# A change to a kernel

A Trainium2 kernel in Tile for eight cores. Each change is traced through the code before it is run; then its result is given, and at the end why.

## The inputs

From the reference program:

~~~python
D_MODEL = 1024
BATCH = 1
SEQ = 256
DEPTH = 2
HGRN_HEADS = 8
HGRN_EXPAND = 128
HGRN_VDIM = 128
HGRN_KEY_WIDTH = HGRN_HEADS * HGRN_EXPAND
HGRN_VAL_WIDTH = HGRN_HEADS * HGRN_VDIM
HGRN_SCALE = HGRN_EXPAND ** -0.5
CHUNK = 64
F_MIN = 1e-6
CONV_CH = D_MODEL
CONV_K = 3
D_FF = 2816
N_EXPERTS = 8
TOP_K = 2
EPS = 1e-6
N_DENSE = (DEPTH + 1) // 2
N_MOE = DEPTH // 2
IN_SPLITS = (HGRN_KEY_WIDTH, HGRN_KEY_WIDTH, HGRN_VAL_WIDTH, HGRN_VAL_WIDTH,
             CONV_CH, CONV_CH, CONV_CH, D_MODEL, D_MODEL)
IN_WIDTH = sum(IN_SPLITS)
kernel_name = "hgrn2_shortconv_gated_merge_moe"
_drawn_inputs = setup_float32
def setup_float32(seed: int = 0) -> dict:
    key = jax.random.key(0)
    ks = jax.random.split(key, 20)
    nrm = lambda k, shape, fan_in: jax.random.normal(k, shape, jnp.float32) * (fan_in ** -0.5)
    gain = lambda k, shape: 1.0 + 0.05 * jax.random.normal(k, shape, jnp.float32)
    return {
        "x": jax.random.normal(ks[0], (BATCH, SEQ, D_MODEL), jnp.float32),
        "w_in": nrm(ks[1], (DEPTH, D_MODEL, IN_WIDTH), D_MODEL),
        "lower_bounds": 0.1 * jax.random.normal(ks[2], (DEPTH, HGRN_KEY_WIDTH), jnp.float32),
        "hgrn_norm_w": gain(ks[3], (DEPTH, HGRN_VDIM)),
        "conv_w": nrm(ks[4], (DEPTH, CONV_K, CONV_CH), CONV_K),
        "w_proj_hgrn": nrm(ks[5], (DEPTH, HGRN_VAL_WIDTH, D_MODEL), HGRN_VAL_WIDTH),
        "w_proj_conv": nrm(ks[6], (DEPTH, CONV_CH, D_MODEL), CONV_CH),
        "w_out": nrm(ks[7], (DEPTH, D_MODEL, D_MODEL), D_MODEL),
        "norm_mix": gain(ks[8], (DEPTH, D_MODEL)),
        "norm_ffn": gain(ks[9], (DEPTH, D_MODEL)),
        "dense_w1": nrm(ks[10], (N_DENSE, D_MODEL, D_FF), D_MODEL),
        "dense_w3": nrm(ks[11], (N_DENSE, D_MODEL, D_FF), D_MODEL),
        "dense_w2": nrm(ks[12], (N_DENSE, D_FF, D_MODEL), D_FF),
        "router_w": nrm(ks[13], (N_MOE, D_MODEL, N_EXPERTS), D_MODEL),
        "expert_w1": nrm(ks[14], (N_MOE, N_EXPERTS, D_MODEL, D_FF), D_MODEL),
        "expert_w3": nrm(ks[15], (N_MOE, N_EXPERTS, D_MODEL, D_FF), D_MODEL),
        "expert_w2": nrm(ks[16], (N_MOE, N_EXPERTS, D_FF, D_MODEL), D_FF),
        "final_norm": gain(ks[17], (D_MODEL,)),
    }
def setup_float32(seed=0):
    import zlib
    import numpy as np
    out = dict(_drawn_inputs(seed))
    spreads = {}
    factors = {'lower_bounds': 4.987}
    for name, (base, spread) in spreads.items():
        noise = np.random.default_rng([zlib.crc32(name.encode()), seed]).standard_normal(out[name].shape)
        drawn = base * np.exp(spread * noise) if base else spread * noise
        out[name] = __import__('jax').numpy.asarray(drawn.astype(out[name].dtype))
    for name, factor in factors.items():
        out[name] = (out[name] * factor).astype(out[name].dtype)
    return out
def setup_inputs():
    return {k: jnp.asarray(v).astype(jnp.bfloat16) for k, v in setup_float32(0).items()}
~~~

## The kernel

This version passes the check below. Parts that the changes do not touch are left out, as marked.

~~~python
import math
import numpy as np
import concourse.bass as bass
from concourse import mybir
BF = mybir.dt.bfloat16
F32 = mybir.dt.float32
H = mybir.dt.float16
AF = mybir.ActivationFunctionType
ALU = mybir.AluOpType
GROUPS = [list(range(8))]
T = 256
EPS = 1e-6
SCALE = 128 ** -0.5
EMAX = 1e17
# ... lines 15 to 17 left out
def input_shard_spec():
    c = ("core_a", "core_b", "hbm")
    return {
        "lower_bounds": (None, c),
        "conv_w": (None, None, c),
# ... lines 23 to 28 left out
        "dense_w2": (None, c, None),
        "expert_w1": (None, c, None, None),
        "expert_w3": (None, c, None, None),
        "expert_w2": (None, c, None, None),
# ... lines 33 to 53 left out
def kernel(tc, ins, outs):
# ... lines 55 to 66 left out
    ctx = [
        tc.sbuf_pool(name="const", bufs=1),
        tc.sbuf_pool(name="wts", bufs=1),
        tc.sbuf_pool(name="act", bufs=1),
        tc.psum_pool(name="psum", bufs=8),
    ]
    cp, wp, ap, pp = [c.__enter__() for c in ctx]
    def ps(shape, dtype=F32):
        return pp.tile(shape, dtype, name="ps", tag="ps")
    def big(name, dtype=H, shape=(128, 8, 256)):
        return ap.tile(list(shape), dtype, name=name, tag="b4", bufs=3)
    def t1(name, dtype=F32):
        return ap.tile([128, 256], dtype, name=name, tag="t1", bufs=8)
    xt = big("xt", BF, (128, 2, 1024))
    xsrc = ins["x"][0].rearrange("(k p) c -> p k c", p=128)
    cst = cp.tile([64, 128], BF, name="cst")
    nc.vector.memset(cst[:], 0.0)
    cc_ = cp.tile([128, NC_], H, name="cc_")
# ... lines 85 to 100 stand in the diff
    def wtile():
        return wp.tile([128, 2048], BF, name="w", tag="w", bufs=NRING)
    def q_mixer(l):
        wv = ins["w_in"][l].rearrange("(k p) (g c) -> p k g c", p=128, g=9)
        srcs = {g: wv[:, :, g, bass.ds(pid * 128, 128)] for g in range(9)}
# ... lines 106 to 120 stand in the diff
            for k0, n in ((0, 4), (4, 4)):
                def go(nm=nm, src=src, k0=k0, n=n):
                    t = wtile()
# ... lines 124 to 140 stand in the diff
            for n in ("expert_w1", "expert_w3"):
                def go(j=j, n=n):
# ... lines 143 to 155 stand in the diff
    q_mixer(1)
    q_experts()
    def behind(i, *gates, kind=None):
        for g in gates:
            tc.add_manual_dep(i.ins, g.ins.name,
# ... lines 161 to 176 stand in the diff
    nc.sync.dma_start(out=ohh[:], in_=cdram[bass.ds(pid, 1), 0:8].to_broadcast([128, 8]))
    fwb = cp.tile([128, 128], BF, name="fwb")
# ... lines 179 to 185 stand in the diff
    dmask = cc_[0:64, O_DM:O_DM + 256].rearrange("p (c s) -> p c s", c=4)
    idb = cp.tile([128, 128], BF, name="idb")
    nc.vector.tensor_copy(idb[:], idh)
# ... lines 189 to 196 stand in the diff
    onef = cp.tile([128, 128], F32, name="onef")
    nc.vector.memset(onef[:], 1.0)
    onesb = cp.tile([128, 128], BF, name="onesb")
    nc.vector.memset(onesb[:], 1.0)
    epsb = cp.tile([128, 1], F32, name="epsb")
    nc.vector.memset(epsb[:], EPS)
    lnsc = cp.tile([128, 1], F32, name="lnsc")
    nc.vector.memset(lnsc[:], math.log(SCALE))
    kk = cp.tile([128, 4, 8, 64], BF, name="kk")
    nc.gpsimd.memset(kk[:], 0.0)
    vp = cp.tile([128, 258], H, name="vp")
    nc.gpsimd.memset(vp[:, 0:2], 0.0)
    hT0 = big("hT0")
    ssq = ap.tile([128, 2], F32, name="ssq")
    junk = big("junk", BF, (128, 2, 1024))
    for tb in range(2):
        nc.scalar.activation(junk[:, tb], xt[:, tb], AF.Square, accum_out=ssq[:, tb:tb + 1])
    pts = []
    for h in range(2):
        pt = ps([128, 4, 256], BF)
        for tb in range(2):
            for k in range(4):
                nc.tensor.transpose(pt[:, k, tb * 128:(tb + 1) * 128],
                                    xt[:, tb, (h * 4 + k) * 128:(h * 4 + k + 1) * 128], idb[:])
        pts.append(pt)
# ... lines 222 to 242 stand in the diff
        behind(nc.vector.tensor_sub(lbd[:], lbb[:, 0], lbb[:, 1]), gate)
        nc.vector.tensor_scalar_min(lbd[:], lbd[:], 80.0)
        nc.scalar.activation(lbd[:], lbd[:], AF.Exp)
        nc.scalar.activation(lbd[:], lbd[:], AF.Ln, bias=1.0)
        nc.scalar.activation(lb_b[:], lbd[:], AF.Exp, scale=-1.0)
# ... lines 248 to 254 stand in the diff
            d = cp.tile([128, 128], H, name=f"cdg{l}{j}")
            nc.gpsimd.tensor_scalar_mul(d[:], idh, cw[:, 42 + 3 * l + j:43 + 3 * l + j])
            cdiag[l, j] = d
    conv_diags(0)
    RW = 148
    class Exchange:
        def __init__(self, *names):
            self.buf = {n: ap.tile([128, 8, RW if n[0] == "x" else 128], F32, name=n, tag="rx_" + n, bufs=1) for n in names}
            self.names = names
            self.cm = tc.collective(replica_groups=GROUPS, shared_outs=[b[:] for b in self.buf.values()], sems=len(names))
            self.c = self.cm.__enter__()
        def send(self, name, src, w, **pattern):
            g = self.buf[name][:, :, 0:w]
            sem = self.c.sems[self.names.index(name)]
            n = self.c.remote_dma_broadcast_einops(g, src, remote_sem=sem, **pattern)
            self.c.wait_inc(sem, n, acquire=[self.buf[name][:]])
            return g
        def ag(self, name, src, w):
            return self.send(name, src, w, repeat="R p f -> S p R f")
        def a2a(self, name, src, w):
            return self.send(name, src, w, rearrange="R p S f -> S p R f")
        def close(self):
            self.cm.__exit__(None, None, None)
# ... lines 278 to 302 stand in the diff
        nc.vector.tensor_scalar_mul(m[:, 0:128].bitcast(H), x_own[:], cw[:, wcol:wcol + 1])
        xsq = ap.tile([128, 256], BF, name="xsq")
# ... lines 305 to 319 stand in the diff
        def tproj(g):
            p = ps([128, 2, 128])
            for tb in range(2):
                for k in range(8):
                    nc.tensor.matmul(p[:, tb], lhsT=hT[:, k, tb * 128:(tb + 1) * 128], rhs=wt[l, g][:, k, :],
                                     start=(tb == 0 and k == 0), stop=(tb == 1 and k == 7))
            return p
        two = lambda t: t[:].rearrange("p (b s) -> p b s", b=2)
        c48 = lambda t: t[:].rearrange("p (c b s) -> p c b s", c=4, s=8)
        pf = tproj(1)
# ... lines 330 to 335 stand in the diff
        nc.scalar.activation(Lf[:], ef[:], AF.Ln, bias=1.0)
        sgf = ap.tile([128, 2, 128], F32, name="sgf")
        logf = ap.tile([128, 2, 128], F32, name="logf")
        if l == 0:
            nc.vector.tensor_scalar(logf[:], Lf[:], -1.0, math.log(1e-6), ALU.mult, ALU.max)
            nc.scalar.activation(sgf[:], Lf[:], AF.Exp, scale=-1.0)
        else:
            nc.scalar.activation(sgf[:], Lf[:], AF.Exp, scale=-1.0)
            ff = ap.tile([128, 2, 128], F32, name="ff", tag="t1", bufs=8)
            nc.vector.tensor_mul(ff[:], sgf[:], omlb_b[:].unsqueeze(1).to_broadcast([128, 2, 128]))
            nc.vector.tensor_add(ff[:], ff[:], lb_b[:].unsqueeze(1).to_broadcast([128, 2, 128]))
            nc.vector.tensor_scalar_max(ff[:], ff[:], 1e-6)
            nc.scalar.activation(logf[:], ff[:], AF.Ln)
        lh = ap.tile([128, 2, 128], H, name="lh")
# ... lines 350 to 359 stand in the diff
        pE = ps([128, 2, 256])
        for i, part in enumerate((lh, ll)):
            for tb in range(2):
                nc.tensor.matmul(pE[:, tb, 0:128 + 2 * NE], lhsT=part[:, tb], rhs=Eh,
                                 start=(i == 0 and tb == 0), stop=(i == 1 and tb == 1))
        kt = ap.tile([128, 2, 128], H, name="kt")
        nc.vector.tensor_scalar(kt[:], sgf[:], -1.0, 1.0, ALU.mult, ALU.add)
        if l == 1:
            nc.vector.tensor_mul(kt[:], kt[:], omlb_h[:].unsqueeze(1).to_broadcast([128, 2, 128]))
# ... lines 369 to 374 stand in the diff
        el = ap.tile([128, 4], F32, name="el")
        nc.vector.tensor_scalar_min(eq[:], eq[:], EMAX)
        nc.scalar.activation(eN[:], pE[:, :, 0:128], AF.Exp, scale=-1.0)
        nc.scalar.activation(eq[:], eq[:], AF.Ln, bias=1.0)
        nc.scalar.activation(ge[:].rearrange("p (b c) n -> p b (c n)", b=2), pE[:, :, 128:128 + 2 * NE], AF.Exp)
        nc.scalar.activation(eq[:], eq[:], AF.Exp, scale=-1.0)
        gate_e = nc.scalar.activation(eP[:], pE[:, :, 0:128], AF.Exp, bias=lnsc[:])
        nc.scalar.activation(el[:].rearrange("p (b c) -> p b c", b=2),
                             pE[:, :, 128:128 + 2 * NE].rearrange("p b (c n) -> p b c n", c=2)[:, :, :, 52], AF.Exp)
        kd = ap.tile([128, 256], BF, name="kd")
        qd = ap.tile([128, 256], BF, name="qd")
        q1 = ap.tile([128, 256], BF, name="q1")
        kS = ap.tile([128, 256], BF, name="kS")
        qs = ap.tile([128, 256], BF, name="qs")
        nc.vector.tensor_mul(two(kd), eN[:], pkt[:])
# ... lines 390 to 399 stand in the diff
            eng.tensor_mul(kk[:, :, i, 0:8 * i].rearrange("p c (j s) -> p c j s", s=8), kd4[:, :, 0:i, :],
                           ge[:, :, OFF[i]:OFF[i] + i].unsqueeze(3).to_broadcast([128, 4, i, 8]))
        for i in (1, 2):
            block_keys(nc.gpsimd, i)
        nc.gpsimd.tensor_mul(c48(kS), c48(kd), gbc(44))
        for i in (7, 6):
            block_keys(nc.vector, i)
        nc.vector.tensor_mul(two(qd), eP[:], pqt[:])
        nc.vector.tensor_mul(c48(q1), c48(qd), gbc(28))
# ... lines 409 to 451 stand in the diff
        Sf = ap.tile([128, 2, 128], F32, name="Sf")
        Sb = ap.tile([128, 3, 128], H, name="Sb")
        nc.scalar.copy(Sf[:, 0], pD[:, 0])
# ... lines 455 to 460 stand in the diff
                             start=(c == 0), stop=False)
        for c in range(4):
            nc.tensor.matmul(pO[:, c * 64:(c + 1) * 64], lhsT=V[:, c, :], rhs=scA[:, c, :],
                             start=False, stop=False)
        ut = t1("ut")
        nc.vector.tensor_mul(ut[:], pu[:], r2[:])
        nc.vector.tensor_mul(vp[:, 2:258], ut[:], pb[:])
# ... lines 468 to 488 stand in the diff
        o2 = ap.tile([128, 256], BF, name="o2")
# ... lines 490 to 495 stand in the diff
        nc.vector.tensor_mul(on[:], pO[:], sgw[:])
        om = ap.tile([128, 128], F32, name="om")
# ... lines 498 to 503 stand in the diff
            nc.vector.tensor_mul(zm[:, i * 256:(i + 1) * 256], p[:], rb[:])
        nc.scalar.activation(zm[:], zm[:], AF.Exp, scale=-1.0)
        nc.vector.tensor_scalar_min(zm[:], zm[:], EMAX)
        nc.scalar.activation(zm[:], zm[:], AF.Ln, bias=1.0)
        nc.scalar.activation(zm[:], zm[:], AF.Exp, scale=-1.0)
        pyb = mm8(wt[l, "w_proj_conv"], ccg)
# ... lines 510 to 531 stand in the diff
        n = 128 if fb < 2 else 96
        pab = []
        for nm in ("dense_w1", "dense_w3"):
            p = ps([128, 256])
            for k in range(8):
                nc.tensor.matmul(p[0:n], lhsT=wt[nm, k][:, fb * 128:fb * 128 + n], rhs=hT[:, k, 0:256],
                                 start=(k == 0), stop=(k == 7))
            pab.append(p)
        if fb == 0:
            rb = bc_rstd(rs)
        za = t1("za")
        nc.vector.tensor_mul(za[0:n], pab[0][0:n], rb[0:n])
        sl = t1("sl")
        last = nc.scalar.activation(sl[0:n], za[0:n], AF.Silu)
        nc.vector.tensor_mul(gf[0:n, fb], sl[0:n], pab[1][0:n])
    exp_table(last)
    ys = ap.tile([128, 8, 128], F32, name="ys", tag="b4", bufs=3)
    for dp in range(4):
        p = ps([128, 2, 256])
        for i in range(2):
# ... lines 552 to 558 stand in the diff
            nc.scalar.copy(ysv, p[:])
        else:
# ... lines 561 to 566 stand in the diff
    yo = t1("yo")
    nc.vector.tensor_mul(yo[:], py[:], rb[:])
    nc.vector.tensor_add(x_own[:], x_own[:], yo[:])
    hT, ss, gate = send_x(ex, "xb", 53)
    ex.close()
    release(8, gate)
    ex = Exchange("ccg", "og", "mg", "xa", "yr", "xc")
    mixer(1, hT, ss, ex)
    MW = 148
# ... lines 576 to 605 stand in the diff
    xkf = xk.rearrange("p r (b c) -> p r b c", b=2)
    ls = ap.tile([128, 2, 9], F32, name="ls")
    gate = nc.vector.tensor_reduce(ls[:], xkf[:, :, :, 64:73].rearrange("p r b c -> p b c r"), mybir.AxisListType.X, ALU.add)
    release(40, gate)
    rt = ap.tile([128, 2], F32, name="rt")
    act_rstd(rt[:].unsqueeze(2), ls[:, :, 8:9], 1024)
    m8 = ap.tile([128, 2, 8], F32, name="m8")
    for tb in range(2):
        nc.vector.max(m8[:, tb], ls[:, tb, 0:8])
    lmul = ap.tile([128, 2, 8], F32, name="lmul")
    nc.vector.tensor_mul(lmul[:], ls[:, :, 0:8], oneh[:].unsqueeze(1).to_broadcast([128, 2, 8]))
    gw = ap.tile([128, 8, 2], F32, name="gw")
    lo = gw[:, 0]
    nc.vector.tensor_reduce(lo, lmul[:], mybir.AxisListType.X, ALU.add)
# ... lines 620 to 634 stand in the diff
    nc.tensor.matmul(ppos[:, 1:2], lhsT=trih, rhs=selh[:, 1:2], start=False, stop=False)
    nc.tensor.matmul(ppos[:, 2:3], lhsT=onesh[:], rhs=selh[:, 0:1], start=False, stop=False)
    nc.tensor.matmul(ppos[:, 2:3], lhsT=onesh[:], rhs=selh[:, 1:2], start=False, stop=True)
    pos = ap.tile([128, 4], F32, name="pos")
    nc.vector.tensor_copy(pos[:, 0:3], ppos[:, 0:3])
    cnt = ap.tile([128, 2], mybir.dt.int32, name="cnt")
    nc.vector.tensor_scalar_max(cnt[:, 0:1], pos[:, 2:3], 64.0)
    n1 = nc.tensor.value_load(cnt[0:1, 0:1], min_val=64, max_val=256)
    r1 = nc.tensor.shape_register(0)
    mv = nc.tensor.move_shape([r1], [[(1, n1)]])
# ... lines 645 to 666 stand in the diff
        pt = pab[fb % 3]
        for w_i, nm in enumerate(("expert_w1", "expert_w3")):
            for k in range(8):
                after_mv(nc.tensor.matmul(dyn(pt[:, w_i]), lhsT=wt[nm, j][:, k, s_i * 128:(s_i + 1) * 128],
                                          rhs=dyn(he[:, k]), start=(k == 0 and w_i == 0), stop=(k == 7 and w_i == 1)))
        sl = t1("sl")
        i = nc.scalar.activation(sl[:], pt[:, 0], AF.Silu)
        ges[fb] = ap.tile([128, 256], BF, name="ge_", tag="ge_", bufs=4)
        nc.vector.tensor_mul(ges[fb][:], sl[:], pt[:, 1])
        return i
    def down(fb):
        j, s_i = divmod(fb, 2)
        for d in range(8):
            after_mv(nc.tensor.matmul(dyn(acc[d // 2][:, d % 2]), lhsT=wt["expert_w2", j][:, s_i, d * 128:(d + 1) * 128],
                                      rhs=dyn(ges[fb][:]), start=(fb == 0 and d % 2 == 0), stop=(fb == 21 and d % 2 == 1)))
    LAG = 2
    for fb in range(22):
        last = up(fb)
        if fb == 1:
            acc += [zeroed() for _ in range(2)]
        if fb == 4:
            for tb in range(2):
                nc.vector.tensor_scalar(Sg[:, tb], iot, pos[:, tb:tb + 1], gw[:, 5, tb:tb + 1], ALU.is_equal, ALU.mult)
            pst = ps([128, 2, 256], H)
            for tb in range(2):
                for sb_ in range(2):
                    nc.tensor.transpose(pst[:, sb_, tb * 128:(tb + 1) * 128], Sg[:, tb, sb_ * 128:(sb_ + 1) * 128], idh)
            SgT = ap.tile([128, 2, 256], H, name="SgT")
            nc.vector.tensor_copy(SgT[:], pst[:])
        if fb >= LAG:
            down(fb - LAG)
    exp_table(last)
    for fb in range(22 - LAG, 22):
        down(fb)
    yT = big("yT")
    yb = big("yb", H, (128, 2, 1024))
    for i in range(4):
        if i % 2:
            nc.scalar.copy(yT[:, 2 * i:2 * i + 2], acc[i][:])
        else:
            nc.vector.tensor_copy(yT[:, 2 * i:2 * i + 2], acc[i][:])
        pyt = ps([128, 2, 256], H)
        for h in range(2):
            for sb_ in range(2):
                nc.tensor.transpose(pyt[:, sb_, h * 128:(h + 1) * 128], yT[:, 2 * i + h, sb_ * 128:(sb_ + 1) * 128], idh)
        if i % 2:
            nc.vector.tensor_copy(yb[:, :, i * 256:(i + 1) * 256], pyt[:])
        else:
            nc.scalar.copy(yb[:, :, i * 256:(i + 1) * 256], pyt[:])
    ys = ap.tile([128, 8, 128], F32, name="ys", tag="b4", bufs=3)
    for dp in range(4):
        p = ps([128, 2, 256])
# ... lines 719 to 731 stand in the diff
            nc.tensor.matmul(pfin[:, tb], lhsT=yr[:, r, tb * 128:(tb + 1) * 128], rhs=idh,
                             start=(r == 0 and tb == 0), stop=(r == 7 and tb == 1))
    fin = ap.tile([128, 2, 128], F32, name="fin")
    nc.vector.tensor_add(fin[:], x1t[:], pfin[:])
# ... lines 736 to 739 left out
    for tb in range(2):
        nc.scalar.activation(fsq[:, tb], fin[:, tb], AF.Square, accum_out=m2f[:, tb, 64:65])
    nc.vector.tensor_mul(msg2[:, :, 0:128], fin[:], fwb[:].unsqueeze(1).to_broadcast([128, 2, 128]))
    xf = ex.ag("xc", m2f[:].rearrange("p b c -> p (b c)"), 132)
    ex.close()
    xf4 = xf.bitcast(H).rearrange("p r (b c) -> p r b c", b=2)
    xff = xf.rearrange("p r (b c) -> p r b c", b=2)
    fs = ap.tile([128, 2, 1], F32, name="fs")
    nc.vector.tensor_reduce(fs[:], xff[:, :, :, 64:65].rearrange("p r b c -> p b c r"), mybir.AxisListType.X, ALU.add)
    rf = ap.tile([128, 2], F32, name="rf")
# ... lines 750 to 756 stand in the diff
~~~

## The check

Each version is built for the chip and then run in the instruction-level simulator with its race detector on. The run must end, and the outputs must be finite and agree with the reference within bounds. A version can fail by a data race, a semaphore race, a deadlock, NaN or inf, wrong values, a read of memory that it has not written, or a refusal by the build. The simulator fills memory that was never written with NaN and refuses most reads of bytes that still belong to an earlier tile. Tile gives a tile its slot at its first write; tiles of one tag take their slots in the order in which the code first writes them, while other ready work may be reordered; a deadlock over slots is found when the kernel is built.

## Change 1, to the kernel above

~~~diff
--- before.py
+++ after.py
@@ -85,16 +85,16 @@
     for tb in range(2):
         nc.scalar.dma_start(out=xt[:, tb], in_=xsrc[:, tb])
     nc.scalar.dma_start(out=cc_[:], in_=cdram[:])
-    nc.scalar.dma_start(out=cst[0:16, :], in_=ins["norm_mix"].rearrange("l (k p) -> (l k) p", p=128))
-    nc.scalar.dma_start(out=cst[40:42, :], in_=ins["hgrn_norm_w"][:, :])
-    nc.scalar.dma_start(out=cst[42:48, :], in_=ins["conv_w"].rearrange("l j c -> (l j) c"))
-    nc.scalar.dma_start(out=cst[48:50, :], in_=ins["lower_bounds"][:, :])
     nc.scalar.preload_act_table_set("natural_log_exp_and_others")
+    nc.sync.dma_start(out=cst[0:16, :], in_=ins["norm_mix"].rearrange("l (k p) -> (l k) p", p=128))
+    nc.sync.dma_start(out=cst[40:42, :], in_=ins["hgrn_norm_w"][:, :])
+    nc.sync.dma_start(out=cst[42:48, :], in_=ins["conv_w"].rearrange("l j c -> (l j) c"))
     pid = nc.sync.partition_id()
     xo_t = ap.tile([128, 2, 128], BF, name="xo_t")
+    cst2 = cp.tile([4, 128], BF, name="cst2")
     def own_loads():
-        nc.sync.dma_start(out=cst[50:52, :], in_=ins["norm_ffn"][:, bass.ds(pid * 128, 128)])
-        nc.sync.dma_start(out=cst[52:54, :], in_=ins["norm_mix"][:, bass.ds(pid * 128, 128)])
+        nc.sync.dma_start(out=cst2[0:2, :], in_=ins["norm_ffn"][:, bass.ds(pid * 128, 128)])
+        nc.sync.dma_start(out=cst2[2:4, :], in_=ins["norm_mix"][:, bass.ds(pid * 128, 128)])
         nc.sync.dma_start(out=xo_t[:], in_=xsrc[:, :, bass.ds(pid * 128, 128)])
     wt = {}
     queue = []
@@ -106,15 +106,14 @@
         for n in ("w_proj_conv", "w_proj_hgrn", "w_out"):
             srcs[n] = ins[n][l].rearrange("(k p) c -> p k c", p=128)
         for a, b in ((1, 0), (2, 6), (4, 5), (3, 7), (8, "w_proj_conv"), ("w_proj_hgrn", "w_out")):
-            def go(a=a, b=b):
-                t = wtile()
-                r = []
-                for i, n in enumerate((a, b)):
-                    v = t[:, i * 1024:(i + 1) * 1024].rearrange("p (k c) -> p k c", k=8)
-                    r.append(nc.sync.dma_start(out=v, in_=srcs[n]))
-                    wt[l, n] = v
-                return r
-            queue.append(go)
+            def go(a=a, b=b, t=[]):
+                t.append(wtile())
+                wt[l, a] = t[0][:, 0:1024].rearrange("p (k c) -> p k c", k=8)
+                return nc.sync.dma_start(out=wt[l, a], in_=srcs[a])
+            def go2(b=b, t=go.__defaults__[2]):
+                wt[l, b] = t[0][:, 1024:2048].rearrange("p (k c) -> p k c", k=8)
+                return nc.sync.dma_start(out=wt[l, b], in_=srcs[b])
+            queue.extend([go, go2])
     def q_dense():
         for nm in ("dense_w1", "dense_w3"):
             src = ins[nm][0].rearrange("(k p) c -> p k c", p=128)
@@ -124,17 +123,17 @@
                     v = t[:, 0:n * 352].rearrange("p (k c) -> p k c", k=n)
                     for k in range(n):
                         wt[nm, k0 + k] = v[:, k, :]
-                    return [nc.sync.dma_start(out=v, in_=src[:, k0:k0 + n])]
+                    return nc.sync.dma_start(out=v, in_=src[:, k0:k0 + n])
                 queue.append(go)
         def go_a():
             t = wtile()
             v = t[:].rearrange("p (k c) -> p k c", k=2)
             wt["dense_w2", 0], wt["dense_w2", 1] = v[:, 0], v[:, 1]
-            return [nc.sync.dma_start(out=v, in_=ins["dense_w2"][0, 0:256].rearrange("(k p) c -> p k c", p=128))]
+            return nc.sync.dma_start(out=v, in_=ins["dense_w2"][0, 0:256].rearrange("(k p) c -> p k c", p=128))
         def go_b():
             t = wtile()
             wt["dense_w2", 2] = t[:, 0:1024]
-            return [nc.sync.dma_start(out=t[0:96, 0:1024], in_=ins["dense_w2"][0, 256:352])]
+            return nc.sync.dma_start(out=t[0:96, 0:1024], in_=ins["dense_w2"][0, 256:352])
         queue.extend([go_a, go_b])
     def q_experts():
         for j in range(11):
@@ -143,13 +142,13 @@
                     t = wtile()
                     v = t[:].rearrange("p (k c) -> p k c", k=8)
                     wt[n, j] = v
-                    return [nc.sync.dma_start(out=v, in_=ins[n][0, 0].rearrange("(k p) c -> p k c", p=128)[:, :, j * 256:(j + 1) * 256])]
+                    return nc.sync.dma_start(out=v, in_=ins[n][0, 0].rearrange("(k p) c -> p k c", p=128)[:, :, j * 256:(j + 1) * 256])
                 queue.append(go)
             def go2(j=j):
                 t = wtile()
                 v = t[:].rearrange("p (k c) -> p k c", k=2)
                 wt["expert_w2", j] = v
-                return [nc.sync.dma_start(out=v, in_=ins["expert_w2"][0, 0, j * 256:(j + 1) * 256, :].rearrange("(k p) c -> p k c", p=128))]
+                return nc.sync.dma_start(out=v, in_=ins["expert_w2"][0, 0, j * 256:(j + 1) * 256, :].rearrange("(k p) c -> p k c", p=128))
             queue.append(go2)
     q_mixer(0)
     q_dense()
@@ -161,16 +160,23 @@
                               mybir.DependencyInfo(kind or mybir.DependencyClass.Sync, mybir.DependencyReason.DATA),
                               reason="order")
         return i
+    NOSYNC = mybir.DependencyClass.NoSync
     def exp_table(gate):
-        behind(nc.scalar.preload_act_table_set("natural_log_exp_and_others"), gate, kind=mybir.DependencyClass.NoSync)
+        behind(nc.scalar.preload_act_table_set("natural_log_exp_and_others"), gate, kind=NOSYNC)
+    def silu_table(gate):
+        behind(nc.scalar.preload_act_table_set("silu_and_others"), gate, kind=NOSYNC)
+    def keep_warm(n, prev):
+        t = ps([128, 512])
+        for _ in range(n):
+            behind(nc.tensor.matmul(t[:], lhsT=onesb[:], rhs=warm[:], start=True, stop=True), prev, kind=NOSYNC)
     def release(n, gate=None):
         for _ in range(min(n, len(queue))):
             d = queue.pop(0)()
             if gate is not None:
-                behind(d[0], gate)
+                behind(d, gate)
                 gate = None
+    release(4)
     own_loads()
-    release(2)
     rw = cp.tile([128, 8], BF, name="rw")
     nc.sync.dma_start(out=rw[:], in_=ins["router_w"][0])
     ohh = cp.tile([128, 8], H, name="ohh")
@@ -179,7 +185,7 @@
     nc.sync.dma_start(out=fwb[:], in_=ins["final_norm"][bass.ds(pid * 128, 128)].unsqueeze(0).to_broadcast([128, 128]))
     lbb = cp.tile([128, 2, 128], BF, name="lbb")
     nc.sync.dma_start(out=lbb[:], in_=ins["lower_bounds"][:, :].unsqueeze(0).to_broadcast([128, 2, 128]))
-    release(10)
+    release(14)
     idh = cc_[:, 0:128]
     trih = cc_[:, O_TRI:O_TRI + 128]
     iot = cc_[:, O_IO:O_IO + 256]
@@ -189,8 +195,9 @@
     idf = cp.tile([128, 128], F32, name="idf")
     nc.vector.tensor_copy(idf[:], idh)
     Eh = cc_[:, O_E:O_E + 128 + 2 * NE]
-    zrow = cp.tile([1, 512], BF, name="zrow")
-    nc.vector.memset(zrow[:], 0.0)
+    warm = cp.tile([128, 512], BF, name="warm")
+    nc.vector.memset(warm[:], 0.0)
+    zrow = warm[0:1, :]
     oneh = cp.tile([128, 8], F32, name="oneh")
     onesh = cp.tile([128, 128], H, name="onesh")
     nc.vector.memset(onesh[:], 1.0)
@@ -222,21 +229,25 @@
     pc = ps([128, 64], BF)
     nc.tensor.transpose(pc[:, 0:64], cst[0:64, :], idb[0:64, 0:64])
     cw = cp.tile([128, 64], F32, name="cw")
-    nc.vector.tensor_copy(cw[:], pc[:])
+    nc.vector.tensor_copy(cw[:, 0:50], pc[:, 0:50])
     for k in range(8):
-        if k % 4 < 2:
+        if k in (2, 5, 7):
+            nc.scalar.mul(hT0[:, k], pts[k // 4][:, k % 4], cw[:, k:k + 1])
+        else:
             nc.vector.tensor_scalar_mul(hT0[:, k], pts[k // 4][:, k % 4], cw[:, k:k + 1])
-        else:
-            nc.scalar.mul(hT0[:, k], pts[k // 4][:, k % 4], cw[:, k:k + 1])
-    po = ps([128, 256], BF)
-    for tb in range(2):
-        nc.tensor.transpose(po[:, tb * 128:(tb + 1) * 128], xo_t[:, tb, :], idb[:])
     x_own = ap.tile([128, 256], F32, name="x_own")
-    nc.scalar.copy(x_own[:], po[:])
+    def own_x():
+        po = ps([128, 256], BF)
+        for tb in range(2):
+            nc.tensor.transpose(po[:, tb * 128:(tb + 1) * 128], xo_t[:, tb, :], idb[:])
+        nc.vector.tensor_copy(x_own[:], po[:])
+        pc2 = ps([128, 4], BF)
+        nc.tensor.transpose(pc2[:], cst2[:], idb[0:4, 0:4])
+        nc.vector.tensor_copy(cw[:, 50:54], pc2[:])
     def late_constants(gate):
         behind(nc.vector.tensor_copy(oneh[:], ohh[:]), gate)
-        rwn = cp.tile([128, 8], F32, name="rwn")
-        nc.vector.tensor_scalar_mul(rwn[:], rw[:], cw[:, 51:52])
+        rwh = cp.tile([128, 8], H, name="rwh")
+        nc.vector.tensor_copy(rwh[:], rw[:])
         lbd = cp.tile([128, 128], F32, name="lbd")
         lb_b = cp.tile([128, 128], F32, name="lb_b")
         omlb_b = cp.tile([128, 128], F32, name="omlb_b")
@@ -248,7 +259,7 @@
         nc.vector.tensor_scalar(omlb_b[:], lb_b[:], -1.0, 1.0, ALU.mult, ALU.add)
         omlb_h = cp.tile([128, 128], H, name="omlb_h")
         nc.vector.tensor_copy(omlb_h[:], omlb_b[:])
-        return rwn, lb_b, omlb_b, omlb_h
+        return rwh, lb_b, omlb_b, omlb_h
     cdiag = {}
     def conv_diags(l):
         for j in range(3):
@@ -278,25 +289,34 @@
     def act_rstd(dst, src, n):
         lnt = ap.tile(list(dst.shape), F32, name="lnt", tag="lnt", bufs=2)
         nc.scalar.activation(lnt[:], src, AF.Ln, bias=epsb[:], scale=1.0 / n)
-        nc.scalar.activation(dst, lnt[:], AF.Exp, scale=-0.5)
+        return nc.scalar.activation(dst, lnt[:], AF.Exp, scale=-0.5)
+    rs_exp = []
     def token_rstd(ss):
         rs = ap.tile([128, 2], F32, name="rs")
-        act_rstd(rs[:], ss, 1024)
+        rs_exp.append(act_rstd(rs[:], ss, 1024))
         return rs
     def bc_rstd(rs):
-        dg = ap.tile([128, 2, 128], F32, name="dg", tag="t1", bufs=8)
+        rh = ap.tile([128, 2], H, name="rh")
+        rl = ap.tile([128, 2], F32, name="rl")
+        nc.vector.tensor_copy(rh[:], rs[:])
+        nc.vector.tensor_sub(rl[:], rs[:], rh[:])
+        dg = ap.tile([128, 2, 2, 128], H, name="dg", tag="t1", bufs=8)
         prs = ps([128, 256])
         for tb in range(2):
-            nc.vector.tensor_scalar_mul(dg[:, tb], idf[:], rs[:, tb:tb + 1])
-        for tb in range(2):
-            nc.tensor.matmul(prs[:, tb * 128:(tb + 1) * 128], lhsT=onef[:], rhs=dg[:, tb], start=(tb == 0), stop=(tb == 1))
+            nc.vector.tensor_scalar_mul(dg[:, 0, tb], idh, rs[:, tb:tb + 1])
+            nc.vector.tensor_scalar_mul(dg[:, 1, tb], idh, rl[:, tb:tb + 1])
+        for i in range(2):
+            for tb in range(2):
+                nc.tensor.matmul(prs[:, tb * 128:(tb + 1) * 128], lhsT=onesh[:], rhs=dg[:, i, tb],
+                                 start=(i == 0 and tb == 0), stop=(i == 1 and tb == 1))
         rb = ap.tile([128, 256], F32, name="rb")
         nc.scalar.copy(rb[:], prs[:])
         return rb
+    pe_last = [None]
     def mm8(w, g):
         p = ps([128, 256])
         for k in range(8):
-            nc.tensor.matmul(p[:], lhsT=w[:, k, :], rhs=g[:, k, 0:256], start=(k == 0), stop=(k == 7))
+            pe_last[0] = nc.tensor.matmul(p[:], lhsT=w[:, k, :], rhs=g[:, k, 0:256], start=(k == 0), stop=(k == 7))
         return p
     def send_x(ex, name, wcol):
         m = ap.tile([128, 130], F32, name="xmsg")
@@ -305,15 +325,16 @@
         nc.scalar.activation(xsq[:], x_own[:], AF.Square)
         pss = ps([128, 2])
         for tb in range(2):
-            nc.tensor.matmul(pss[:, tb:tb + 1], lhsT=xsq[:, tb * 128:(tb + 1) * 128], rhs=onesb[:, 0:1],
+            pe = nc.tensor.matmul(pss[:, tb:tb + 1], lhsT=xsq[:, tb * 128:(tb + 1) * 128], rhs=onesb[:, 0:1],
                              start=(tb == 0), stop=(tb == 1))
         sent = nc.vector.tensor_copy(m[:, 128:130], pss[:])
         g = ex.ag(name, m[:], 130)
         release(2, sent)
+        keep_warm(11, pe)
         ss = ap.tile([128, 2], F32, name="ss")
         gate = nc.vector.tensor_reduce(ss[:], g[:, :, 128:130].rearrange("p r b -> p b r"), mybir.AxisListType.X, ALU.add)
         return g[:, :, 0:128].bitcast(H), ss, gate
-    def mixer(l, hT, ss, ex):
+    def mixer(l, hT, ss, ex, extra=lambda: None):
         rs = token_rstd(ss[:])
         nrs = ap.tile([128, 2], F32, name="nrs")
         nc.vector.tensor_scalar_mul(nrs[:], rs[:], -1.0)
@@ -330,6 +351,7 @@
         ef = ap.tile([128, 2, 128], F32, name="ef", tag="t1", bufs=8)
         for tb in range(2):
             nc.scalar.activation(ef[:, tb], pf[:, tb], AF.Exp, scale=nrs[:, tb:tb + 1])
+        rb = bc_rstd(rs)
         pq = tproj(0)
         nc.vector.tensor_scalar_min(ef[:], ef[:], EMAX)
         Lf = ap.tile([128, 2, 128], F32, name="Lf", tag="t1", bufs=8)
@@ -350,10 +372,19 @@
         ll = ap.tile([128, 2, 128], H, name="ll")
         nc.vector.tensor_copy(lh[:], logf[:])
         nc.vector.tensor_sub(ll[:], logf[:], lh[:])
-        rb = bc_rstd(rs)
         r2 = ap.tile([128, 256], F32, name="r2")
         nc.gpsimd.tensor_mul(r2[:], rb[:], rb[:])
-        pu = mm8(wt[l, 6], hT)
+        p4 = ps([64, 2, 2])
+        for h in range(2):
+            nc.tensor.matmul(p4[:, h], lhsT=idf[:, h * 64:(h + 1) * 64], rhs=rs[:], start=(h == 0), stop=(h == 1))
+        r4 = ap.tile([64, 2, 2], F32, name="r4")
+        nc.vector.tensor_copy(r4[:], p4[:])
+        V = ap.tile([64, 4, 128], H, name="V")
+        pV = ps([64, 4, 128])
+        for c in range(4):
+            for k in range(8):
+                nc.tensor.matmul(pV[:, c], lhsT=hT[:, k, c * 64:(c + 1) * 64], rhs=wt[l, 2][:, k, :],
+                                 start=(c == 0 and k == 0), stop=(c == 3 and k == 7))
         eq = ap.tile([128, 2, 128], F32, name="eq")
         for tb in range(2):
             nc.scalar.activation(eq[:, tb], pq[:, tb], AF.Exp, scale=nrs[:, tb:tb + 1])
@@ -369,6 +400,7 @@
         pkt = ps([128, 2, 128], H)
         for tb in range(2):
             nc.tensor.transpose(pkt[:, tb], kt[:, tb], idh)
+        pu = mm8(wt[l, 6], hT)
         eN = ap.tile([128, 2, 128], F32, name="eN")
         eP = ap.tile([128, 2, 128], F32, name="eP")
         ge = ap.tile([128, 4, NE], F32, name="ge")
@@ -390,10 +422,10 @@
         qh = ap.tile([128, 2, 128], H, name="qh")
         for tb in range(2):
             nc.vector.scalar_tensor_tensor(qh[:, tb], pq[:, tb], rs[:, tb:tb + 1], eq[:, tb], ALU.mult, ALU.mult)
+        pqt = ps([128, 2, 128], H)
+        for tb in range(2):
+            nc.tensor.transpose(pqt[:, tb], qh[:, tb], idh)
         pb = mm8(wt[l, 4], hT)
-        pqt = ps([128, 2, 128], H)
-        for tb in range(2):
-            nc.tensor.transpose(pqt[:, tb], qh[:, tb], idh)
         kd4 = kd[:].rearrange("p (c j s) -> p c j s", c=4, s=8)
         gbc = lambda a: ge[:, :, a:a + 8].unsqueeze(3).to_broadcast([128, 4, 8, 8])
         def block_keys(eng, i):
@@ -409,43 +441,19 @@
         for i in (5, 4, 3):
             block_keys(nc.vector, i)
         nc.gpsimd.tensor_mul(c48(qs), c48(qd), gbc(36))
-        p4 = ps([64, 2, 2])
-        for h in range(2):
-            nc.tensor.matmul(p4[:, h], lhsT=idf[:, h * 64:(h + 1) * 64], rhs=rs[:], start=(h == 0), stop=(h == 1))
-        r4 = ap.tile([64, 2, 2], F32, name="r4")
-        nc.scalar.copy(r4[:], p4[:])
-        V = ap.tile([64, 4, 128], H, name="V")
-        pV = ps([64, 4, 128])
-        def values(c):
-            for k in range(8):
-                nc.tensor.matmul(pV[:, c], lhsT=hT[:, k, c * 64:(c + 1) * 64], rhs=wt[l, 2][:, k, :],
-                                 start=(c == 0 and k == 0), stop=(c == 3 and k == 7))
-        values(0)
-        values(1)
+        for c in range(4):
+            nc.scalar.mul(V[:, c], pV[:, c], r4[:, c % 2, c // 2:c // 2 + 1])
+        pk = ps([64, 3, 128], BF)
+        for c in range(3):
+            nc.tensor.transpose(pk[:, c, :], kS[:, c * 64:(c + 1) * 64], idb[:])
+        kST = ap.tile([64, 3, 128], BF, name="kST")
+        nc.vector.tensor_copy(kST[:], pk[:])
         pB = ps([64, 4, 64])
         for c in range(4):
             nc.tensor.matmul(pB[:, c, :], lhsT=kd[:, c * 64:(c + 1) * 64], rhs=qd[:, c * 64:(c + 1) * 64],
                              start=(c == 0), stop=(c == 3))
         scB = ap.tile([64, 4, 64], H, name="scB")
         nc.vector.tensor_mul(scB[:], pB[:], dmask)
-        values(2)
-        values(3)
-        for c in range(4):
-            nc.scalar.mul(V[:, c], pV[:, c], r4[:, c % 2, c // 2:c // 2 + 1])
-        pg = mm8(wt[l, 3], hT)
-        pA = ps([64, 4, 64])
-        for c in range(4):
-            for i in range(8):
-                nc.tensor.matmul(pA[:, c, 8 * i:8 * i + 8], lhsT=kk[:, c, i, :],
-                                 rhs=q1[:, c * 64 + 8 * i:c * 64 + 8 * i + 8],
-                                 start=(c == 0 and i == 0), stop=(c == 3 and i == 7))
-        pk = ps([64, 3, 128], BF)
-        for c in range(3):
-            nc.tensor.transpose(pk[:, c, :], kS[:, c * 64:(c + 1) * 64], idb[:])
-        kST = ap.tile([64, 3, 128], BF, name="kST")
-        nc.vector.tensor_copy(kST[:], pk[:])
-        scA = ap.tile([64, 4, 64], H, name="scA")
-        nc.scalar.copy(scA[:], pA[:])
         pD = ps([128, 3, 128])
         for c in range(3):
             nc.tensor.matmul(pD[:, c, :], lhsT=kST[:, c, :], rhs=V[:, c, :], start=(c == 0), stop=(c == 2))
@@ -455,6 +463,24 @@
         nc.vector.scalar_tensor_tensor(Sf[:, 1], Sf[:, 0], el[:, 1:2], pD[:, 1], ALU.mult, ALU.add)
         nc.vector.scalar_tensor_tensor(Sb[:, 2], Sf[:, 1], el[:, 2:3], pD[:, 2], ALU.mult, ALU.add)
         nc.scalar.copy(Sb[:, 0:2], Sf[:])
+        pg = mm8(wt[l, 3], hT)
+        zg = t1("zg")
+        nc.vector.tensor_mul(zg[:], pg[:], rb[:])
+        sg = t1("sg")
+        nc.scalar.activation(sg[:], zg[:], AF.Exp, scale=-1.0)
+        nc.vector.tensor_scalar_min(sg[:], sg[:], EMAX)
+        nc.scalar.activation(sg[:], sg[:], AF.Ln, bias=1.0)
+        nc.scalar.activation(sg[:], sg[:], AF.Exp, scale=-1.0)
+        sgw = t1("sgw")
+        nc.vector.scalar_tensor_tensor(sgw[:], zg[:], cw[:, 40 + l:41 + l], sg[:], ALU.mult, ALU.mult)
+        pA = ps([64, 4, 64])
+        for c in range(4):
+            for i in range(8):
+                nc.tensor.matmul(pA[:, c, 8 * i:8 * i + 8], lhsT=kk[:, c, i, :],
+                                 rhs=q1[:, c * 64 + 8 * i:c * 64 + 8 * i + 8],
+                                 start=(c == 0 and i == 0), stop=(c == 3 and i == 7))
+        scA = ap.tile([64, 4, 64], H, name="scA")
+        nc.scalar.copy(scA[:], pA[:])
         pO = ps([128, 256])
         for c in range(4):
             nc.tensor.matmul(pO[:, c * 64:(c + 1) * 64], lhsT=V[:, c, :], rhs=scB[:, c, :],
@@ -468,21 +494,6 @@
         pcg = mm8(wt[l, 5], hT)
         ct = t1("ct")
         nc.vector.tensor_mul(ct[:], pcg[:], rb[:])
-        pcv = ps([128, 256])
-        for j in range(3):
-            nc.tensor.matmul(pcv[:], lhsT=cdiag[l, j][:], rhs=vp[:, j:j + 256], start=(j == 0), stop=(j == 2))
-        ccm = ap.tile([128, 128], F32, name="ccm")
-        nc.vector.tensor_mul(ccm[:].bitcast(H), ct[:], pcv[:])
-        ccg = ex.ag("ccg", ccm[:], 128).bitcast(H)
-        zg = t1("zg")
-        nc.vector.tensor_mul(zg[:], pg[:], rb[:])
-        sg = t1("sg")
-        nc.scalar.activation(sg[:], zg[:], AF.Exp, scale=-1.0)
-        nc.vector.tensor_scalar_min(sg[:], sg[:], EMAX)
-        nc.scalar.activation(sg[:], sg[:], AF.Ln, bias=1.0)
-        nc.scalar.activation(sg[:], sg[:], AF.Exp, scale=-1.0)
-        sgw = t1("sgw")
-        nc.vector.scalar_tensor_tensor(sgw[:], zg[:], cw[:, 40 + l:41 + l], sg[:], ALU.mult, ALU.mult)
         for c in range(1, 4):
             nc.tensor.matmul(pO[:, c * 64:(c + 1) * 64], lhsT=Sb[:, c - 1, :], rhs=qs[:, c * 64:(c + 1) * 64],
                              start=False, stop=(c == 3))
@@ -490,6 +501,12 @@
         nc.scalar.activation(o2[:], pO[:], AF.Square)
         pN = ps([128, 256])
         nc.tensor.matmul(pN[:], lhsT=onesb[:], rhs=o2[:], start=True, stop=True)
+        pcv = ps([128, 256])
+        for j in range(3):
+            nc.tensor.matmul(pcv[:], lhsT=cdiag[l, j][:], rhs=vp[:, j:j + 256], start=(j == 0), stop=(j == 2))
+        ccm = ap.tile([128, 128], F32, name="ccm")
+        nc.vector.tensor_mul(ccm[:].bitcast(H), ct[:], pcv[:])
+        ccg = ex.ag("ccg", ccm[:], 128).bitcast(H)
         ro = t1("ro")
         act_rstd(ro[:], pN[:], 128)
         on = t1("on")
@@ -498,6 +515,7 @@
         sent = nc.vector.tensor_mul(om[:].bitcast(H), on[:], ro[:])
         og = ex.ag("og", om[:], 128).bitcast(H)
         release(2, sent)
+        extra()
         zm = ap.tile([128, 512], F32, name="zm")
         for i, g in enumerate((8, 7)):
             p = mm8(wt[l, g], hT)
@@ -510,22 +528,25 @@
         mb = t1("mb")
         nc.vector.tensor_mul(mb[:], pyb[:], zm[:, 0:256])
         pya = mm8(wt[l, "w_proj_hgrn"], og)
+        ya = pe_last[0]
         ma = t1("ma")
         nc.vector.tensor_mul(ma[:], pya[:], zm[:, 256:512])
         mm = ap.tile([128, 128], F32, name="mm")
         sent = nc.vector.tensor_add(mm[:].bitcast(H), ma[:], mb[:])
         mg = ex.ag("mg", mm[:], 128).bitcast(H)
         release(2, sent)
+        keep_warm(9, ya)
         pw = mm8(wt[l, "w_out"], mg)
         nc.vector.tensor_add(x_own[:], x_own[:], pw[:])
         return gate_e
     ex = Exchange("ccg", "og", "mg", "xa", "yr", "xb")
-    gate = mixer(0, hT0, ssq, ex)
-    rwn, lb_b, omlb_b, omlb_h = late_constants(gate)
+    gate = mixer(0, hT0, ssq, ex, own_x)
+    rwh, lb_b, omlb_b, omlb_h = late_constants(gate)
     conv_diags(1)
     hT, ss, gate = send_x(ex, "xa", 50)
-    release(3, gate)
+    release(4, gate)
     rs = token_rstd(ss[:])
+    silu_table(rs_exp[-1])
     rb = None
     gf = ap.tile([128, 3, 256], H, name="gf")
     for fb in range(3):
@@ -552,7 +573,7 @@
             d = 2 * dp + i
             for fb in range(3):
                 n = 128 if fb < 2 else 96
-                nc.tensor.matmul(p[:, i], lhsT=wt["dense_w2", fb][0:n, d * 128:(d + 1) * 128], rhs=gf[0:n, fb],
+                pe = nc.tensor.matmul(p[:, i], lhsT=wt["dense_w2", fb][0:n, d * 128:(d + 1) * 128], rhs=gf[0:n, fb],
                                  start=(i == 0 and fb == 0), stop=(i == 1 and fb == 2))
         ysv = ys[:, 2 * dp:2 * dp + 2].bitcast(H)
         if dp % 2:
@@ -561,6 +582,7 @@
             nc.vector.tensor_copy(ysv, p[:])
     yr = ex.a2a("yr", ys[:], 128).bitcast(H)
     release(2, last)
+    keep_warm(10, pe)
     py = ps([128, 256])
     for r in range(8):
         nc.tensor.matmul(py[:], lhsT=idh, rhs=yr[:, r, 0:256], start=(r == 0), stop=(r == 7))
@@ -576,30 +598,36 @@
     msgf = ap.tile([128, 2, MW // 2], F32, name="msg")
     nc.vector.memset(msgf[:, :, 64:], 0.0)
     msg = msgf[:].rearrange("p b c -> p (b c)").bitcast(H).rearrange("p (b c) -> p b c", b=2)
-    xsq = t1("xsq")
+    xsq = ap.tile([128, 256], BF, name="xsq")
     nc.scalar.activation(xsq[:], x_own[:], AF.Square)
     xw = ap.tile([128, 256], H, name="xw")
+    xwl = ap.tile([128, 256], H, name="xwl")
     nc.vector.tensor_scalar_mul(xw[:], x_own[:], cw[:, 51:52])
+    nc.vector.scalar_tensor_tensor(xwl[:], x_own[:], cw[:, 51:52], xw[:], ALU.mult, ALU.subtract)
     ptk = ps([128, 2, 128], H)
     for tb in range(2):
         nc.tensor.transpose(ptk[:, tb], xw[:, tb * 128:(tb + 1) * 128], idh)
     plg = ps([128, 2, 16])
     for tb in range(2):
-        nc.tensor.matmul(plg[:, tb, 0:8], lhsT=x_own[:, tb * 128:(tb + 1) * 128], rhs=rwn[:], start=(tb == 0), stop=False)
-        nc.tensor.matmul(plg[:, tb, 8:9], lhsT=xsq[:, tb * 128:(tb + 1) * 128], rhs=onef[:, 0:1], start=False, stop=(tb == 1))
+        nc.tensor.matmul(plg[:, tb, 8:9], lhsT=xsq[:, tb * 128:(tb + 1) * 128], rhs=onesb[:, 0:1], start=(tb == 0), stop=False)
+    for i, part in enumerate((xw, xwl)):
+        for tb in range(2):
+            pe = nc.tensor.matmul(plg[:, tb, 0:8], lhsT=part[:, tb * 128:(tb + 1) * 128], rhs=rwh[:],
+                                  start=False, stop=(i == 1 and tb == 1))
     nc.vector.tensor_copy(msg[:, :, 0:128], ptk[:])
     sent = nc.vector.tensor_copy(msgf[:, :, 64:73], plg[:, :, 0:9])
     xk = ex.ag("xa", msgf[:].rearrange("p b c -> p (b c)"), MW)
     release(2, sent)
     def zeroed():
         t = ps([128, 2, 256])
-        nc.tensor.matmul(t[:].rearrange("p a b -> p (a b)"), lhsT=zrow[:, 0:128], rhs=zrow[:], start=True, stop=True)
+        nc.tensor.matmul(t[:].rearrange("p a b -> p (a b)"), lhsT=zrow[:, 0:128], rhs=zrow, start=True, stop=True)
         return t
     px1 = ps([128, 2, 128])
     for tb in range(2):
         nc.tensor.transpose(px1[:, tb], x_own[:, tb * 128:(tb + 1) * 128], idf[:])
     x1t = ap.tile([128, 2, 128], F32, name="x1t")
     nc.scalar.copy(x1t[:], px1[:])
+    keep_warm(5, pe)
     pab = [zeroed() for _ in range(3)]
     acc = [zeroed() for _ in range(2)]
     xk4 = xk.bitcast(H).rearrange("p r (b c) -> p r b c", b=2)
@@ -620,15 +648,16 @@
     m0, m1 = m8[:, :, 0], m8[:, :, 1]
     selh = ap.tile([128, 2], H, name="selh")
     nc.vector.tensor_tensor(selh[:], lo, m1, ALU.is_ge)
+    self_ = gw[:, 6]
+    nc.vector.tensor_copy(self_, selh[:])
     nc.vector.tensor_add(gw[:, 1], m0, m1)
     nc.vector.scalar_tensor_tensor(gw[:, 2], lo, -2.0, gw[:, 1], ALU.mult, ALU.add)
     nc.vector.tensor_mul(gw[:, 2], gw[:, 2], rt[:])
     nc.vector.tensor_scalar_min(gw[:, 2], gw[:, 2], 80.0)
-    nc.scalar.activation(gw[:, 3], gw[:, 2], AF.Exp)
+    silu_table(nc.scalar.activation(gw[:, 3], gw[:, 2], AF.Exp))
     nc.vector.tensor_scalar_add(gw[:, 3], gw[:, 3], 1.0)
     nc.vector.reciprocal(gw[:, 4], gw[:, 3])
     nc.vector.tensor_mul(gw[:, 5], gw[:, 4], selh[:])
-    nc.vector.tensor_mul(gw[:, 6], rt[:], selh[:])
     ppos = ps([128, 4])
     nc.tensor.matmul(ppos[:, 0:1], lhsT=trih, rhs=selh[:, 0:1], start=True, stop=False)
     nc.tensor.matmul(ppos[:, 1:2], lhsT=onesh[:], rhs=selh[:, 0:1], start=False, stop=False)
@@ -645,22 +674,27 @@
     def after_mv(i):
         tc.add_manual_dep(i.ins, mv.ins.name,
                           mybir.DependencyInfo(mybir.DependencyClass.NoSync, mybir.DependencyReason.DATA), reason="shape")
-    S = ap.tile([128, 2, 256], H, name="S")
+    dyn = lambda a: a.shape_from_register(r1)
+    S = ap.tile([128, 2, 256], BF, name="S")
+    xn = big("xn", BF, (128, 2, 1024))
+    xnv = lambda tb, a, b: xn[:, tb].rearrange("p (r c) -> p r c", r=8)[:, a:b]
+    nc.scalar.mul(xnv(0, 0, 8), xk4[:, :, 0, 0:128], rt[:, 0:1])
+    nc.scalar.mul(xnv(1, 0, 4), xk4[:, 0:4, 1, 0:128], rt[:, 1:2])
     Sg = ap.tile([128, 2, 256], H, name="Sg")
     for tb in range(2):
-        nc.vector.tensor_scalar(S[:, tb], iot, pos[:, tb:tb + 1], gw[:, 6, tb:tb + 1], ALU.is_equal, ALU.mult)
+        nc.vector.tensor_scalar(S[:, tb], iot, pos[:, tb:tb + 1], self_[:, tb:tb + 1], ALU.is_equal, ALU.mult)
+    nc.vector.tensor_scalar_mul(xnv(1, 4, 8), xk4[:, 4:8, 1, 0:128], rt[:, 1:2])
     he = big("he", BF)
     for kp in range(4):
-        pgt = ps([128, 2, 256])
+        pgt = (pab + acc)[kp]
         for i in range(2):
             for tb in range(2):
-                nc.tensor.matmul(pgt[:, i], lhsT=xk4[:, 2 * kp + i, tb, 0:128], rhs=S[:, tb],
-                                 start=(i == 0 and tb == 0), stop=(i == 1 and tb == 1))
+                after_mv(nc.tensor.matmul(dyn(pgt[:, i]), lhsT=xn[:, tb, (2 * kp + i) * 128:(2 * kp + i + 1) * 128], rhs=dyn(S[:, tb]),
+                                          start=(i == 0 and tb == 0), stop=(i == 1 and tb == 1)))
         if kp % 2:
             nc.scalar.copy(he[:, 2 * kp:2 * kp + 2], pgt[:])
         else:
             nc.vector.tensor_copy(he[:, 2 * kp:2 * kp + 2], pgt[:])
-    dyn = lambda a: a.shape_from_register(r1)
     ges = {}
     def up(fb):
         j, s_i = divmod(fb, 2)
@@ -719,13 +753,14 @@
         for i in range(2):
             d = 2 * dp + i
             for sb_ in range(2):
-                nc.tensor.matmul(p[:, i], lhsT=yb[:, sb_, d * 128:(d + 1) * 128], rhs=SgT[:, sb_],
+                pe = nc.tensor.matmul(p[:, i], lhsT=yb[:, sb_, d * 128:(d + 1) * 128], rhs=SgT[:, sb_],
                                  start=(i == 0 and sb_ == 0), stop=(i == 1 and sb_ == 1))
         if dp % 2:
             nc.scalar.copy(ys[:, 2 * dp:2 * dp + 2].bitcast(H), p[:])
         else:
             nc.vector.tensor_copy(ys[:, 2 * dp:2 * dp + 2].bitcast(H), p[:])
     yr = ex.a2a("yr", ys[:], 128).bitcast(H)
+    keep_warm(12, pe)
     pfin = ps([128, 2, 128])
     for tb in range(2):
         for r in range(8):
@@ -750,7 +785,11 @@
     act_rstd(rf[:].unsqueeze(2), fs[:], 1024)
     ot = big("ot", BF, (128, 2, 1024))
     for tb in range(2):
-        nc.vector.tensor_scalar_mul(ot[:, tb].rearrange("p (r c) -> p r c", r=8), xf4[:, :, tb, 0:128], rf[:, tb:tb + 1])
+        o3 = ot[:, tb].rearrange("p (r c) -> p r c", r=8)
+        if tb:
+            nc.scalar.mul(o3, xf4[:, :, tb, 0:128], rf[:, tb:tb + 1])
+        else:
+            nc.vector.tensor_scalar_mul(o3, xf4[:, :, tb, 0:128], rf[:, tb:tb + 1])
         nc.sync.dma_start(out=out[tb * 128:(tb + 1) * 128, :], in_=ot[:, tb])
     for c in reversed(ctx):
         c.__exit__(None, None, None)
~~~

### Trace

1. The diff in order.
 - `cst` loads move to `nc.sync`; `lower_bounds` rows 48:50 are dropped; rows 50:54 become `cst2` [4,128].
 - Each mixer weight pair splits into `go`/`go2` sharing one `w` tile; queue entries return one instruction.
 - `silu_table` and `keep_warm` (one `ps` tile per call of `keep_warm`) are new; release counts become 4, 14 and, in the dense part, 4.
 - `zrow` becomes row 0 of `warm` [128,512].
 - `cw` is filled in two parts; `own_x` runs inside mixer 0.
 - `rwn` becomes `rwh`; `bc_rstd` uses an fp16 split.
 - The mixer order changes: `prs`, `p4`, `pV`, `pu`, `pqt`, `pk`, `pD`, `pg`, `pA`, `pcv`.
 - MoE: `xsq` becomes BF, `xwl` is new, `plg` is reordered, `S` becomes BF, `xn` takes tag `b4`, and the gather writes `(pab + acc)[kp]` with a register shape.
 - The final scaling is split between two engines.

2. Are all `cw` columns written before use? `tensor_copy(cw[:, 0:50], pc[:, 0:50])` gives 0..49; rows 16:40 and 48:50 of `cst` come from the memset. Readers here are 0..7, 40+l (40, 41) and 42+3l+j (42..47). Columns 50..53 come from `pc2`: `cst2[0:2]` is `norm_ffn`, giving 50 and 51, and `cst2[2:4]` is `norm_mix`, giving 52 and 53. The readers are `send_x(ex, "xa", 50)`, column 51 in the MoE, and 53 for "xb", all after `extra()` in mixer 0. Columns 48, 49 and 54..63 have no printed reader. `x_own` is first written in `own_x`, before `tensor_add(x_own[:], x_own[:], pw[:])` at that mixer's end. Mixer 1 gets the empty lambda, so the residual is not overwritten.

3. Does the mutable default mix tiles? `t=[]` is evaluated anew at each `def go`, and `go.__defaults__` is (a, b, t), so index 2 is that pair's own list. `go` runs first and appends; `go2` reads `t[0]`. Columns 0:1024 and 1024:2048 are disjoint halves.

4. Are the weights released before their reads? The queue holds 12 + 6 + 12 + 33 entries. 4 + 14 = 18 covers mixer 0 and dense. Mixer 0 releases 2 + 2, `send_x` 2, then 4, then 2: 12, exactly mixer 1's entries, and every count is even, so no pair is split. "xb" gives 2 and `release(8, gate)` 8: 10 expert entries. Mixer 1 gives 4 and the router send 2, making 16; `release(40, gate)` takes the remaining 17. Tile order is unchanged, and fewer expert tiles are asked for early than before. `behind(d, gate)` now receives an instruction, and every queue function returns one.

5. Can the reordered mixer run out of the 8 `ps` slots? First writes run `pf, prs, pq, p4, pV, pE, pkt, pu, pqt, pb, pk, pB, pD, pg, pA, pO`. `pf` ends with `ef`, `prs` with the copy to `rb`, `p4` with `r4`, `pq` with `qh`, `pE` with the exponentials. In code order the live ones at `pb` are at most pV, pE, pkt, pu, pqt, pb: six. `pV` ends at the `V` scaling, needing only `r4`. At `pO` the long holders are `pu` and `pb`; `pk`, `pB`, `pD`, `pg`, `pA` each end in a copy or multiply needing no later PSUM tile. `pu` and `pb` end at `ut` and `vp`, before `pcg`. No cycle forms.

6. Does `keep_warm` hold a slot or collide? It writes [128,512] fp32, 2048 bytes, one bank, never read, with start=True on each matmul, so the tile is free once they finish. Its operands `onesb` and `warm` are memset before any call. The NoSync edge goes to an earlier PE matmul. `zrow = warm[0:1, :]` is zero and [1,512], so `zeroed` still writes exact zeros.

7. Does `bc_rstd` accumulate properly? `dg` is [128,2,2,128] fp16, 1024 bytes, equal to a t1 slot. Only (i=0, tb=0) starts; (0,1) finds its bits cleared and overwrites; (1,0) and (1,1) add. The Trainium skill's PSUM page states this: the first matmul clears the bits of the whole bank, and others overwrite clear columns. The sum is rh + fp16(rl), accurate well past the need. t1 occupancy: `zg, sg, sgw, ut, ct, ro, on` is seven at worst, with earlier ones already dead.

8. Router logits: does fp16 change the selection? `xw + xwl` carries about 22 bits of x times the norm weight, and `rwh` holds the bf16 weight except for tiny subnormals. In `plg`, column 8 at tb=0 starts; column 8 at tb=1 overwrites; the `xw` pass overwrites columns 0:8 in each half; `xwl` adds. The operand pairs are fp16/fp16 and BF/BF. The BF square sum has averaged rounding only.

9. The gather: could unwritten PSUM columns, or stale data in `acc[0]`, reach an output? Take n1 = 64. The `pgt` tiles are pab0, pab1, pab2, acc0, each zeroed over 512 columns. The register-shaped matmuls write columns 0:64 of each half; the first clears bits, not data, so 64:256 stay zero and the full copy into `he` is finite. Later `down(0)` on `acc[0]` starts at d=0 and overwrites 0:64; d=1 overwrites its own 0:64, whose bits that start cleared. Beyond 64 both halves still hold zeros, because gather and down use the same r1. For n1 = 256 everything is overwritten. `after_mv` orders the gather behind `mv`; `dyn` is defined earlier now. The copies to `he` read `pgt` before `up` rewrites it, a tracked dependency on the same tiles, and `up` needs `he` in any case.

10. Is `xn` fully written and equal in meaning? tb 0 ranks 0..7 on scalar, tb 1 ranks 0..3 on scalar and 4..7 on vector: all 2048 elements. `rt` moved from `S` into `xn`; `S` is 0 or 1 through `self_`, copied before its use. Both scalars of `tensor_scalar` are fp32. `b4` has three slots: `xn` dies at the gather, `he` after the last `up`, then `yT, yb, ys, ot` follow in order. PSUM peaks at pab 3 + acc 4 + `pst` = 8, which fits.

11. Tables: `silu_table` sits behind the last `Exp` before the Silu phase, and `exp_table(last)` follows it; the scalar work between is copy, mul and Silu. The Trainium skill's ScalarE page says a pass puts a load before each activation that needs one. The final `o3` views have matching [128,8,128] shapes. SBUF growth is under 2 KiB (`xwl` 512 bytes, `cst2` 256, small columns); the total cannot be formed because NRING is not printed.

12. No fault stands. The riskiest new access is the partial write into `acc[0]`, closed by `zeroed()` and by `start=(fb == 0 and d % 2 == 0)` over the same r1 width. What remains is unprinted space and the `silu_and_others` name. The forecast is a pass.

Verdict before the run: it passes the check (chance of passing: 83 in 100).

### Result

The version passed the check.

## Why change 1 passed

A near version read memory that it had not written, or went out of bounds:

~~~text
concourse.bass_interp.WorkerFailure: Worker process crashed during simulation: 1 (exit code 1), 2 (exit code 1), 3 (exit code 1), 4 (exit code 1), 5 (exit code 1), 6 (exit code 1), 7 (exit code 1), 8 (exit code 1)
Worker 1 raised RuntimeError: Attempt to read data for psum tensor ps_1418 (id: 85) accessed memory that's potentially conflicting with
- ps_603 (line 75, id: 29)
- ps_999 (line 75, id: 53)
- ps_1295 (line 75, 
~~~

From that version to this one:

~~~diff
--- before.py
+++ after.py
@@ -687,5 +687,5 @@
     he = big("he", BF)
     for kp in range(4):
-        pgt = ps([128, 2, 256])
+        pgt = (pab + acc)[kp]
         for i in range(2):
             for tb in range(2):
~~~

The place most likely to break is the gather, whose matmuls became register-shaped: `after_mv(nc.tensor.matmul(dyn(pgt[:, i]), ..., rhs=dyn(S[:, tb]), ...))`. They may write as few as 64 of the 256 columns in each half, yet `tensor_copy(he[:, 2 * kp:2 * kp + 2], pgt[:])` and its `nc.scalar.copy` twin read the full width. The tile must therefore be wholly written beforehand. `pgt = (pab + acc)[kp]` takes `pab[0]` to `pab[2]` and `acc[0]`, each made by `zeroed()`, whose matmul writes all 512 fp32 columns as zeros.

The near version differs only in `pgt = ps([128, 2, 256])`: a fresh tile whose slot had belonged to other tiles. Its dynamic matmuls own only the columns they write, so the full copy reads bytes of the slot's former tenants. The message says this: reading psum tensor `ps_1418` "accessed memory that's potentially conflicting with" `ps_603`, `ps_999` and `ps_1295`. That `ps_1418` is a `pgt` tile is likely, since the message does not name the reader. The rule is the checker's: most reads of bytes that still belong to an earlier tile are refused, this full copy's among them.

Reuse is also sound for accumulation. The gather leaves `acc[0]` beyond the register width at zero, and `down(0)` begins with `start=(fb == 0 and d % 2 == 0)` over the same width.

On a chip. No chip run of this version is shown, and a pass in the simulator leaves that open.

The trace in hindsight. The forecast was right. Step 9 decided it: it asked whether unwritten PSUM columns could reach an output and closed the question with the zeroed `pab` and `acc` tiles; the near version's failure is that same question with the zeroing gone.



The result settles the doubts of step 12 for this build: the unprinted space sum and the name `silu_and_others`. Step 11 left the space total open because NRING is not printed; that part rested on an omitted line.

To carry over. When a matmul's output becomes register-shaped while its reader stays full width, check that the same PSUM tile was written over its whole width first, and that later accumulation into a reused tile restarts over the same columns.
